# A change to a kernel

A Trainium2 kernel in Tile. Each change is traced through the code before it is run; then its result is given, and at the end why.

## The inputs

From the reference program:

~~~python
D_MODEL = 1024
BATCH = 1
SEQ = 512
DEPTH = 2
A_GROUPS = 8
A_GROUP_DIM = 64
A_WIDTH = A_GROUPS * A_GROUP_DIM
A_CHUNK = 128
B_HEADS = 8
B_HEAD_DIM = 64
B_WIDTH = B_HEADS * B_HEAD_DIM
B_BRANCHES = ((128, 1), (512, 4), (2048, 16))
B_BLOCK = 128
C_HEADS = 4
C_DK = 128
C_DV = 256
C_GATE_RANK = 16
C_TAU = 16.0
C_CHUNK = 64
D_FF = 2816
CONV_W = 3
EPS = 1e-6
NEG = -1e30
N_EVEN = (DEPTH + 1) // 2
N_ODD = DEPTH // 2
EVEN_IN = 2 * A_WIDTH + 3 * B_WIDTH
ODD_IN = 2 * C_HEADS * C_DK + 2 * C_HEADS * C_DV + C_GATE_RANK
N_HEADS_ATTN = 8
HEAD_DIM = 64
N_KV_GROUPS = 2
HEADS_PER_GROUP = N_HEADS_ATTN // N_KV_GROUPS
D_ATTN = N_HEADS_ATTN * HEAD_DIM
D_KV = N_KV_GROUPS * HEAD_DIM
D_CONV = D_MODEL - D_ATTN
CONV_WIDTH = 3
CMP_BLOCK = 32
CMP_STRIDE = 16
CMP_OVERLAP = CMP_BLOCK // CMP_STRIDE
CMP_HIDDEN = 256
SEL_BLOCK = 64
SEL_RATIO = SEL_BLOCK // CMP_STRIDE
N_SELECT = 16
WINDOW = 512
Q_BLOCK = 128
ROPE_THETA = 500000.0
ROPE_DIM = HEAD_DIM // 4
NEG_INF = -1e30
def setup_inputs(seed=0):
    out = dict(first_inputs(seed))
    for name, value in second_inputs(seed + 1).items():
        if name != "x":
            out[name + "_2"] = value
    return out
def setup_inputs(seed=0):
    import zlib
    import numpy as np
    out = dict(_drawn_inputs(seed))
    spreads = {}
    factors = {'ev_a_ln_b': 8.0,
     'ev_q_g': 5.195,
     'ev_k_g': 4.489,
     'ffn_conv_b': 4.357,
     'cmp_pe_k_2': 8.0,
     'cmp_pe_v_2': 2.941,
     'ffn2_norm_post_2': 2.714}
    for name, (base, spread) in spreads.items():
        noise = np.random.default_rng([zlib.crc32(name.encode()), seed]).standard_normal(out[name].shape)
        drawn = base * np.exp(spread * noise) if base else spread * noise
        out[name] = __import__('jax').numpy.asarray(drawn.astype(out[name].dtype))
    for name, factor in factors.items():
        out[name] = (out[name] * factor).astype(out[name].dtype)
    return out
~~~

## The kernel

This version passes the check below. Parts that the changes do not touch are left out, as marked.

~~~python
from contextlib import ExitStack
import heapq
import math
from itertools import chain
import concourse.bass as bass
import concourse.tile as tile
from concourse import mybir
F32 = mybir.dt.float32
F32R = mybir.dt.float32r
I32 = mybir.dt.int32
AF = mybir.ActivationFunctionType
ALU = mybir.AluOpType
AX = mybir.AxisListType
S = 512
D = 1024
NT = 4
KB = 8
# ... lines 18 to 20 left out
def rows(ap, n):
    return bass.AP(tensor=ap.tensor, offset=ap.offset, ap=[[0, 128], [1, n]])
HALF = [slice(0, 512), slice(512, 1024)]
def tok(t):
    return slice(t * 128, t * 128 + 128)
class Core:
    def __init__(self, ctx, tc):
# ... lines 28 to 31 left out
        self.arena = pool("arena", bufs=1)
        self.wraw = pool("wraw", bufs=2)
        self.wsp = pool("wsp", bufs=11)
        self.tmp = pool("tmp", bufs=2)
        self.tiny = pool("tiny", bufs=3)
        self.diag = pool("diag", bufs=3)
        self.psum = pool("psum", bufs=8, space=bass.MemoryType.PSUM)
# ... lines 39 to 45 stand in the diff
        heapq.heappush(self.queue, (self.clk + us, self.seq, tag, fn))
    def pop(self):
        fn = heapq.heappop(self.queue)[3]
        was, self.inside = self.inside, True
        fn()
        self.inside = was
    def tick(self):
        while not self.inside and self.queue and self.queue[0][0] <= self.clk:
            self.pop()
    def ensure(self, tag):
        while any(e[2] == tag for e in self.queue):
            self.pop()
    def flush(self):
        while self.queue:
            self.pop()
    def mm(self, out, a, b, start, stop, us=None, loose=False):
# ... lines 62 to 68 left out
    def tr(self, out, src):
        self.clk += 0.213
        self.nc.tensor.transpose(out, src, self.ident)
        self.tick()
    def mm3(self, out, a, b, start, stop):
        self.mm(out, a[0], b[0], start, False)
        self.mm(out, a[0], b[1], False, False)
        return self.mm(out, a[1], b[0], False, stop)
    def bank(self, shape=(128, 512)):
        return self.psum.tile(list(shape), F32, name="ps")
    def big(self, shape, dtype=F32, name="big"):
        return self.arena.tile(list(shape), dtype, name=name, tag="big", bufs=4)
    def mid(self, shape, dtype=F32, name="mid"):
        return self.arena.tile(list(shape), dtype, name=name, tag="mid", bufs=7)
    def small(self, n, name="sm"):
        return self.arena.tile([128, n], F32, name=name, tag="sm", bufs=1)
    def load(self, ap, shape):
        raw = self.wraw.tile(list(shape), F32, name="raw")
# ... lines 87 to 94 stand in the diff
        self.split_to(hi, lo, src)
        return hi, lo
    def rstd(self, ss, n, w, k=1.0):
        nc = self.nc
        r = self.tiny.tile([128, w], F32, name="rstd")
        nc.vector.tensor_scalar(r, ss, 1.0 / (n * k * k), EPS / (k * k), op0=ALU.mult, op1=ALU.add)
        nc.gpsimd.tensor_tensor(r, r, self.mhalf.to_broadcast([128, w]), op=ALU.pow)
        return r
    def new_xt(self):
        self.xh = self.big([128, KB, S], F32R, "xth")
# ... lines 105 to 115 stand in the diff
        nc = self.nc
        x = self.x[t]
        acc = acc or [self.bank() for _ in range(2)]
        xp = self.tmp.tile([128, D], F32, name="xn")
        ss = self.tiny.tile([128, 2], F32, name="ss2")
# ... lines 121 to 130 stand in the diff
                for j in range(4):
                    self.mm(ps[:, j], xp[:, tok(4 * b + j)], dg, True, True, us=0.213)
                put(t, b, ps)
        self.after(wait, pe, ("xt", t))
    def new_forms(self):
        self.sums = []
        self.raw4 = self.big([128, 4, 4, 256], F32, "raw4")
# ... lines 138 to 141 left out
    def put_forms(self, t, b, ps):
# ... lines 143 to 153 left out
        else:
# ... lines 155 to 163 left out
                nc.gpsimd.tensor_sub(q[1], q[1], q[3])
                form("s4", q[1])
            self.sums.append(sums)
    def need_x(self, *ts):
        for t in ts:
            self.ensure(("xt", t))
# ... lines 170 to 198 stand in the diff
        if tok_outer:
            for t in range(NT):
                self.need_x(t)
                ps = self.bank()
                for k in range(KB):
                    step(ps, t, k)
                    yield
                evac(t, ps)
        else:
            self.need_x(*range(NT))
            ps = [self.bank() for _ in range(NT)]
            for k in range(KB):
                for t in range(NT):
                    step(ps[t], t, k)
                    yield
            for t in range(NT):
                evac(t, ps[t])
    def proj_feat(self, w, c0, n, evac):
        self.need_x(*range(NT))
        raw = self.load(w[:, c0:c0 + n].rearrange("(k p) c -> p k c", p=128), (128, KB, n))
        w2 = [self.piece(raw[:, 4 * q:4 * q + 4]) for q in range(2)]
        ps = self.bank()
# ... lines 221 to 224 left out
    def ffn_weights(self, w, p):
        nc = self.nc
        raw = self.load(w[:, p * 256:p * 256 + 256].rearrange("(k p) c -> p k c", p=128), (128, KB, 256))
# ... lines 228 to 234 left out
        def rest():
# ... lines 236 to 238 left out
    def ffn(self, wg, wu, wd, finish, conv=None, late=4):
# ... lines 240 to 257 left out
        live, ahead = {}, 2
        def quad(d, j, e):
            return d[:, j].rearrange("p (a e c) -> p a e c", a=2, e=2)[:, :, e]
        def half(bank, e):
            return bank[:, 256 * e:256 * e + 256].rearrange("p (a c) -> p a c", a=2)
        def first(m):
            w, n, p = todo[m]
            r, b21, rest = self.ready.pop() if self.ready else self.ffn_weights(w, p)
# ... lines 266 to 289 left out
        def last(m):
            _, n, p = todo[m]
# ... lines 292 to 300 left out
                c = self.tmp.tile([128, 2, S], F32, name="xn")
# ... lines 302 to 325 left out
        jit = [self.mid([128, 2, 2, S], F32R, "jit") for _ in range(2)]
        def part(f):
            q = jit[f // 2 % 2][:, f % 2]
            self.split_to(q[:, 0], q[:, 1], h3[f // 8][:, f % 8])
            return q[:, 0], q[:, 1]
        self.outproj(wd, FB, part, late, finish)
    def stack_q(self, q2, t, pt):
        nc = self.nc
        for e in range(2):
            src = pt[e * 64:e * 64 + 64]
            nc.scalar.copy(q2[0:64, e::2, tok(t)], src)
            nc.vector.tensor_sub(q2[64:128, e::2, tok(t)], src, q2[0:64, e::2, tok(t)].bitcast(F32))
    def attend(self, units, mask8, srings, prings, depth=3, fill=None, share=0.0):
        nc = self.nc
        ns, np_ = len(srings), len(prings)
        def scores(m, u):
            n = max(256, (u.i + 1) * 128)
            ps = self.bank()
            self.mm(ps[:, :n], u.q, u.kh[:, :n], True, False)
            self.mm(ps[:, :n], u.q, u.kl[:, :n], False, True)
            s = srings[m % ns]
            nm = self.tiny.tile([128, 1], F32, name="nm")
            den = self.tiny.tile([128, 1], F32, name="den")
            m0 = 384 - 128 * u.i
            nc.vector.tensor_tensor_reduce(out=s[:, :n], in0=ps[:, :n], in1=mask8[:, m0:m0 + n], scale=-0.125,
                                           scalar=3e38, op0=ALU.add, op1=ALU.min, accum_out=nm)
            nc.scalar.activation(s[:, :n], s[:, :n], AF.Exp, bias=nm, scale=-1.0, accum_out=den)
            rec = self.tiny.tile([128, 1], F32, name="rec")
            nc.vector.reciprocal(rec, den)
            dg = self.diag.tile([128, 128], F32, name="dg")
            if u.gate is None:
                nc.gpsimd.tensor_scalar(dg, self.ident, rec, None, op0=ALU.mult)
            else:
                nc.gpsimd.tensor_scalar(dg, self.ident, rec, u.gate, op0=ALU.mult, op1=ALU.mult)
            return lambda: probs(m, u, s, dg)
        def probs(m, u, s, dg):
            pt = self.bank()
            for j in range(u.i + 1):
                self.mm(pt[:, tok(j)], s[:, tok(j)], dg, True, True, us=0.213)
            hi, lo = prings[m % np_]
# ... lines 366 to 368 left out
        def values(u, hi, lo):
            po = u.out()
            dst = po.tile[:64, tok(u.i)]
            with ExitStack() as st:
                if po.last is not None:
                    st.enter_context(self.tc.issue_after(po.last.ins))
                for j in range(u.i + 1):
                    vh, vl = u.v(j)
# ... lines 377 to 382 left out
        def turn():
            if s1:
                s2.append(s1.pop(0)())
            if len(s2) > 1 or not s1:
                s2.pop(0)()
            if fill is not None:
                fill(share)
        for m, u in enumerate(units):
            if u.before is not None:
                u.before()
            s1.append(scores(m, u))
            if len(s1) >= depth:
# ... lines 395 to 400 stand in the diff
        self.fresh, self.mix, self.next_w = True, None, None
    def start(self):
        self.buf = self.k.big([128, 2, D], F32, "gains")
        for e, g in enumerate((self.post, self.pre)):
            if g is not None:
                self.k.nc.sync.dma_start(self.buf[:, e], rows(g, D))
    def __call__(self, t, acc):
        k, nc = self.k, self.k.nc
        x = k.x[t]
        if self.mix is not None:
            yc, rs = self.mix
# ... lines 412 to 417 left out
        else:
            post = self.buf[:, 0]
            sq = k.tmp.tile([128, D], F32, name="xn")
            ss = k.tiny.tile([128, 2], F32, name="ss2")
            for b in range(2):
                nc.scalar.activation(sq[:, HALF[b]], acc[b], AF.Square, scale=1 / (32 * self.scale),
                                     accum_out=ss[:, b:b + 1])
            nc.vector.tensor_mul(acc[0], acc[0], post[:, HALF[0]])
            r = k.inv(ss, EPS / self.scale ** 2)
            nc.vector.tensor_mul(acc[1], acc[1], post[:, HALF[1]])
            for b in range(2):
                nc.vector.scalar_tensor_tensor(x[:, HALF[b]], acc[b], r, x[:, HALF[b]], op0=ALU.mult, op1=ALU.add)
                if self.out is not None:
                    nc.sync.dma_start(self.out[tok(t), HALF[b]], x[:, HALF[b]])
        if self.out is None:
# ... lines 433 to 439 stand in the diff
        self.tile, self.last = tile, None
class Unit:
    def __init__(self, **k):
        self.gate = self.done = self.before = None
        self.start = self.stop = True
        self.__dict__.update(k)
def go(gen):
    for _ in gen:
        pass
def even_mixer(k, p, late, finish):
    nc, tc = k.nc, k.tc
    cst = k.mid([128, 1928], F32, "cst")
    cut = {}
    at = 0
    for n, w in (("ln_g", 512), ("ln_b", 512), ("q_g", 64), ("k_g", 64)):
        cut[n] = cst[:, at:at + w]
        nc.sync.dma_start(cut[n], rows(p[n], w))
        at += w
    for n, w in (("mask8", 640), ("low", 128), ("bsT", 8)):
        cut[n] = cst[:, at:at + w]
# ... lines 460 to 470 stand in the diff
        st = k.tiny.tile([128, 6], F32, name="st")
        mv = k.tiny.tile([128, 2], F32, name="mv")
        nc.vector.bn_stats(st, g)
        nc.vector.bn_aggr(mv, st)
        r = k.rstd(mv[:, 1:2], 1.0, 1)
        nc.vector.tensor_scalar(g, g, mv[:, 0:1], r, op0=ALU.subtract, op1=ALU.mult)
        nc.vector.tensor_mul(g, g, lg)
        nc.vector.tensor_add(g, g, lb)
        k.split_to(vnh[:, t], vnl[:, t], g)
    go(k.proj_tok(p["w_in"], 512, 512, ev_v, tok_outer=True))
    wsr = k.load(p["wsT"], (128, 8, 128))
    nc.vector.tensor_mul(wsr, wsr, low.unsqueeze(1).to_broadcast([128, 8, 128]))
    ws = [k.piece(wsr[:, 4 * q:4 * q + 4]) for q in range(2)]
    def chunk(f):
        ps = k.bank((128, 2, 4, 64))
        for e in range(2):
# ... lines 487 to 500 stand in the diff
    kn = k.mid([128, NT, 8, 64], F32, "kn")
    def qk_norm(ps, g, dst):
        p3 = ps.rearrange("p (h c) -> p h c", h=8)
        sq = k.tmp.tile([128, 512], F32, name="xn")
        nc.scalar.activation(sq, ps, AF.Square)
        ss = k.tiny.tile([128, 8], F32, name="ss8")
        nc.vector.reduce_sum(ss, sq.rearrange("p (h c) -> p h c", h=8), axis=AX.X)
        r = k.rstd(ss, 64, 8)
        nc.vector.tensor_mul(dst, p3, r.unsqueeze(2).to_broadcast([128, 8, 64]))
        nc.vector.tensor_mul(dst, dst, g.unsqueeze(1).to_broadcast([128, 8, 64]))
    def ev_q(t, ps):
        qn = k.tmp.tile([128, 8, 64], F32, name="xn")
        qk_norm(ps, gq, qn)
        def pe():
            pt = k.bank((128, 4, 128))
            for j in range(4):
                k.tr(pt[:, j], qn[:, 2 * j:2 * j + 2])
            k.stack_q(q2, t, pt)
        k.after(4, pe, "q")
    go(k.proj_tok(p["w_in"], 1024, 512, ev_q))
    go(k.proj_tok(p["w_in"], 1536, 512, lambda t, ps: qk_norm(ps, gk, kn[:, t])))
    vhl = k.big([128, 2, NT, 512], F32R, "vhl")
    vh, vl = vhl[:, 0], vhl[:, 1]
# ... lines 524 to 533 stand in the diff
        def pe():
# ... lines 535 to 541 stand in the diff
        po = Bank(None)
        def out(po=po):
            if po.tile is None:
                po.tile = k.bank()
            return po
        def done(po=po, h=h):
# ... lines 548 to 554 stand in the diff
            if i == 0 and h < 7:
                u.before = lambda h=h: kf.update({h + 1: keys(h + 1)})
            if i == 2 and h < 7:
# ... lines 558 to 579 stand in the diff
    go(k.proj_tok(p["w_in"], 1024, 512, lambda t, ps: ev_v(t, ps, 0), tok_outer=True))
    b = k.mid([128, 4, S], F32, "b")
    la = k.mid([128, 4, S], F32, "la")
    ga = k.tmp.tile([16, S], F32, name="xn")
    def ev_ga(ps):
        nc.scalar.copy(ga, ps[:16])
        k.after(2, log_a, "ga")
    def log_a():
# ... lines 588 to 593 left out
        nc.scalar.activation(la, la, AF.Exp, scale=-1.0)
        nc.scalar.activation(la, la, AF.Ln, bias=1.0)
        nc.vector.tensor_sub(la, b, la)
        for h in range(4):
            for t in range(NT):
                nc.vector.tensor_tensor_scan(b[:, h, tok(t)], k.ones.to_broadcast([128, 128]), la[:, h, tok(t)], 0.0,
                                             op0=ALU.mult, op1=ALU.add)
    go(k.proj_feat(p["w_in"], 3072, 16, ev_ga))
    go(k.proj_tok(p["w_in"], 1536, 512, lambda t, ps: ev_v(t, ps, 512)))
# ... lines 603 to 726 stand in the diff
    c16 = k.const.tile([128, NT, 16], F32, name="c16")
    s16 = k.const.tile([128, NT, 16], F32, name="s16")
    pi = k.tmp.tile([128, NT], I32, name="xn")
    nc.sync.dma_start(pi, pos.rearrange("o (t p) -> p (o t)", p=128))
    wk = k.mid([128, 128], F32, "wk")
    pf, fr = wk[:, 0:NT], wk[:, 8:16]
    nc.vector.tensor_copy(pf, pi)
    nc.sync.dma_start(fr, rows(inv_freq, 8))
    ang, q, r = [wk[:, c:c + 32].rearrange("p (t f) -> p t f", t=NT) for c in (32, 64, 96)]
    nc.vector.tensor_mul(ang, pf.unsqueeze(2).to_broadcast([128, NT, 8]), fr.unsqueeze(1).to_broadcast([128, NT, 8]))
    big = 1.5 * 2.0 ** 23
    nc.vector.tensor_scalar(q, ang, 1.0 / (2 * math.pi), None, op0=ALU.mult)
    nc.vector.tensor_scalar(q, q, big, None, op0=ALU.add)
    nc.vector.tensor_scalar(q, q, -big, None, op0=ALU.add)
    rest, part = 2 * math.pi, ang
    for bits in (5, 13, 21, None):
# ... lines 743 to 745 left out
        part = r
# ... lines 747 to 755 left out
def hybrid_mixer(k, p, cs, late, finish):
    nc, tc = k.nc, k.tc
    w_in = p["w_in"]
    c16, s16 = cs
    cst = k.mid([128, 2048], F32, "cst")
    at = [0]
# ... lines 762 to 769 left out
    small = {}
    for n, sh in (("pe", (2, 16)), ("cw", (3, 4)), ("gn", (8,)), ("cm", (NT, NCMP)), ("rv", (1,)), ("causal", (640,))):
        small[n] = cell(*sh)
# ... lines 773 to 786 left out
    kk, vv = (kkt[:, 0], kkt[:, 1]), (vvt[:, 0], vvt[:, 1])
# ... lines 788 to 801 left out
    def keys(t, src, kind):
        kd = kds[count[0] % 4]
        count[0] += 1
        nc.scalar.copy(kd, src.rearrange("p (g c) -> p g c", g=2).unsqueeze(2).to_broadcast([128, 2, 2, 64]))
        rope(kd.rearrange("p g e c -> p (g e) c"), t, 4)
        def pe():
            ps = k.bank((128, 4, 128))
            for g in range(2):
                k.tr(ps[:, g], kd[:, g])
            k.split_to(kk[0][:, 2 * kind:2 * kind + 2, tok(t)], kk[1][:, 2 * kind:2 * kind + 2, tok(t)],
                       ps[:, :2])
        k.after(3, pe, ("kk", t))
    def ev_b(t, ps):
        cd = k.tmp.tile([128, 4, 2, 64], F32, name="xn")
        nc.scalar.copy(cd, ps[:, 0:256].rearrange("p (g c) -> p g c", g=4).unsqueeze(2).to_broadcast([128, 4, 2, 64]))
        def pe():
            pk = k.bank((128, 4, 128))
            for c in range(4):
                k.tr(pk[:, c], cd[:, c])
            c0 = t * 128
            nc.scalar.copy(k2[0:64, :, c0:c0 + 128], pk[0:64])
            e = 1 if t == 0 else 0
            nc.vector.tensor_copy(k2[64:128, :, c0 + e - 1:c0 + 127], pk[64:128, :, e:])
# ... lines 825 to 827 left out
    go(k.proj_tok(w_in, 512, 512, ev_b, tok_outer=True))
    flat = {}
    def flats(kind):
        f = k.tmp.tile([128, 16, 2, NCMP], F32, name="xn")
        for g in range(2):
            for u in range(2):
                src = k2[:, 2 * kind + g, 16 * u:496 + 16 * u].rearrange("p (n l e) -> p l n e", n=NCMP, l=8)
                nc.vector.tensor_add(f[:, 8 * u:8 * u + 8, g], src[:, :, :, 0],
                                     small["pe"][:, kind, 8 * u:8 * u + 8].unsqueeze(2).to_broadcast([128, 8, NCMP]))
        dst = k.mid([128, 16, 2, 2 * NCMP], F32R, "flat")
# ... lines 838 to 850 left out
    go(k.proj_tok(w_in, 1024, 280, ev_c, tok_outer=True))
    def ev_a(t, ps):
        rq = k.tmp.tile([128, 8, 64], F32, name="xn")
        nc.scalar.copy(rq, ps.rearrange("p (h c) -> p h c", h=8))
        def raw():
            pt = k.bank((128, 4, 128))
# ... lines 857 to 861 left out
        def turned():
            pt = k.bank((128, 4, 128))
            for j in range(4):
                k.tr(pt[:, j], rq[:, 2 * j:2 * j + 2])
            k.stack_q(q2, t, pt)
        k.after(1, raw, ("q", t))
    nc.gpsimd.memset(kc, 0.0)
    def hidden(kind, w1):
        ps = k.bank()
        for q in range(2):
            raw = k.load(w1[q * 1024:q * 1024 + 1024].rearrange("(l p) c -> p l c", p=128), (128, 8, 256))
# ... lines 873 to 880 left out
        h = k.tmp.tile([124, 256], F32, name="xn")
# ... lines 882 to 885 left out
        ps = k.bank((128, 2, 2, 62))
# ... lines 887 to 895 left out
        nc.scalar.activation(hu, hu, AF.Exp, scale=-2 * (2 / math.pi) ** 0.5)
# ... lines 897 to 901 left out
            hv = k.tmp.tile([128, 2, 2, 4, 32], F32, name="xn")
# ... lines 903 to 908 left out
        ps = k.bank((128, 2, NCMP))
# ... lines 910 to 921 left out
    def comp_scores(t):
        k.ensure(("q", t))
        ps = k.bank((128, 4, 128))
# ... lines 925 to 932 left out
        mx = k.tiny.tile([128, 8], F32, name="mx")
        nc.vector.reduce_max(mx, s3, axis=AX.X)
        nc.vector.tensor_sub(s3, s3, mx.unsqueeze(2).to_broadcast([128, 8, NCMP]))
        nc.scalar.activation(s3, s3, AF.Exp, scale=0.125)
# ... lines 937 to 943 left out
        def turn():
            ps = k.bank((128, 2, 128))
            for g in range(2):
                k.tr(ps[:, g], sc[:, 4 * g:4 * g + 4])
            nc.scalar.copy(pc[:, :, tok(t)], ps)
        k.after(6, turn, "pc")
    q2 = k.big([128, 8, S], F32R, "q2")
    qr = k.mid([128, 4, S], F32, "qr")
    go(k.proj_tok(w_in, 0, 512, ev_a, tok_outer=True))
    k.ensure("fl")
    def others():
        yield from hidden(0, p["w1_k"])
        yield from hidden(1, p["w1_v"])
        yield from conv_steps(k, p, small["cw"], small["gn"], w_in)
    rest = others()
    def fill(us):
        end = k.clk + us
        while k.clk < end:
            if next(rest, 0) is None:
                continue
            break
    p["sq"] = misc[:, 1536:2048]
    oT = k.mid([128, 4, S], F32, "oT")
    oq = misc[:, 1024:1536]
    pr = k.mid([128, 4, S], F32R, "pr")
    sr = k.mid([128, 4, S], F32, "sr")
    units, early = [], []
    for h in range(8):
# ... lines 972 to 977 left out
        def comp(ps, start, h=h, g=g):
            a = 32 * (h % 4)
            k.mm(ps[:64], vc[a:a + 32, g], pc[a:a + 32, g], start, True, us=0.86)
        def done(po=po, h=h, b=b, comp=comp):
            dst = oT[b:b + 64, h // 2]
# ... lines 983 to 999 left out
        for i in range(NT):
            for kind in range(2):
# ... lines 1002 to 1010 left out
                units.append(u)
    k.attend(units, causal, [sr[:, j] for j in range(4)], [(pr[:, 2 * j], pr[:, 2 * j + 1]) for j in range(2)],
             fill=fill, share=1.2)
    go(rest)
    k.flush()
    hs = k.big([128, 4, 2, S], F32R, "hs")
    ss = k.bank()
    for t in range(NT):
# ... lines 1019 to 1030 stand in the diff
    else:
        sq = k.tmp.tile([128, S], F32, name="xn")
        k.nc.scalar.activation(sq, src, AF.Square)
        k.nc.gpsimd.tensor_add(acc, acc, sq)
def conv_steps(k, p, cw, gn, w_in):
    nc = k.nc
    cv = k.mid([128, 4, S], F32, "cv")
    for f in range(4):
# ... lines 1039 to 1042 left out
        u = k.tmp.tile([128, S], F32, name="xn")
# ... lines 1044 to 1047 left out
        nc.scalar.activation(y, u, AF.Copy, scale=cw[:, 2, f:f + 1])
        for j in (1, 2):
            nc.vector.scalar_tensor_tensor(y[:, j:], u[:, :S - j], cw[:, 2 - j, f:f + 1], y[:, j:],
                                           op0=ALU.mult, op1=ALU.add)
        yield from k.proj_feat(w_in, 1304 + 128 * f, 128, lambda ps: ev(ps, "b"))
        nc.vector.tensor_mul(y, keep["b"], y)
        for e in ((), (0, 1), (2,), (3,))[f]:
            squares(k, p["sq"], cv[:, e], e == 0)
    yc = p["yc"] = k.big([128, NT, D], F32, "yc")
    hc = k.big([128, 4, 2, S], F32R, "hc")
    ws, rs = [], []
    for e in range(2):
# ... lines 1060 to 1066 stand in the diff
            k.mm(ss[:, t:t + 1], p["sq"][:, tok(t)], k.ones, True, True, us=0.06)
        rs.append(k.rstd(ss[:, 0:NT], 512, NT))
    k.after(3, norm, "cn")
    for t in range(NT):
        for b in range(2):
            ps = k.bank()
            for f in range(4):
                k.mm3(ps, (hc[:, f, 0, tok(t)], hc[:, f, 1, tok(t)]), ws[f][b], f == 0, f == 3)
# ... lines 1075 to 1098 stand in the diff
            if l % 2 == 0:
                p = {n: a["ev_" + n] for n in ("w_in", "ln_g", "ln_b", "wsT", "bsT", "q_g", "k_g", "w_out")}
                p.update(mask8=a["mask8"], low=a["low"])
                even_mixer(k, p, LATE, fin)
            else:
                p = {n: a["od_" + n] for n in ("w_in", "w_a2", "ba", "head_g", "w_out")}
                p.update(low=a["low"])
                gla_mixer(k, p, LATE, fin)
            pre = a["norm_mix_g"][l + 1] if l + 1 < DEPTH else a["ffn1_norm_pre_2"][0]
            fin = Finish(k, pre=pre, forms=l + 1 == DEPTH)
            if l + 1 == DEPTH:
                fin.next_w = a["ffn1_w_gate_2"][0]
            k.ffn(*[a["ffn_" + n][l] for n in FFN_N], fin, conv=a["ffn_conv"][l], late=LATE)
        cs = rope_tables(k, a["positions_2"], a["inv_freq"])
        for l in range(DEPTH):
            k.ffn(*[a[f"ffn1_{n}_2"][l] for n in FFN_N],
                  Finish(k, post=a["ffn1_norm_post_2"][l], scale=0.5, pre=a["mix_norm_pre_2"][l]), late=LATE)
            p = {n: a[m][l] for n, m in (("w_in", "w_in_2"), ("w1_k", "cmp_w1_k_2"), ("w2_k", "cmp_w2_k_2"),
                                         ("w1_v", "cmp_w1_v_2"), ("w2_v", "cmp_w2_v_2"), ("w_out", "w_out_2"),
                                         ("pe", "pe_2"), ("cw", "cw_2"), ("gn", "gn_2"))}
# ... lines 1119 to 1125 stand in the diff
            if not last:
                fin.next_w = a["ffn1_w_gate_2"][l + 1]
            k.ffn(*[a[f"ffn2_{n}_2"][l] for n in FFN_N], fin, late=LATE)
        k.flush()
def arrays(i):
    import numpy as np
    i = {n: np.asarray(v) for n, v in i.items()}
    a = {n: i[n] for n in ("norm_mix_g", "norm_ffn_g", "ffn_w_gate", "ffn_w_up", "ffn_w_down", "positions_2",
# ... lines 1134 to 1178 left out
~~~

## The check

Each version is built for the chip and then run in the instruction-level simulator with its race detector on. The run must end, and the outputs must be finite and agree with the reference within bounds. A version can fail by a data race, a semaphore race, a deadlock, NaN or inf, wrong values, a read of memory that it has not written, or a refusal by the build. The simulator fills memory that was never written with NaN and refuses most reads of bytes that still belong to an earlier tile. Tile gives a tile its slot at its first write; tiles of one tag take their slots in the order in which the code first writes them, while other ready work may be reordered; a deadlock over slots is found when the kernel is built.

## Change 1, to the kernel above

~~~diff
--- before.py
+++ after.py
@@ -39,7 +39,7 @@
         self.mhalf = self.const.tile([128, 1], F32, name="mhalf")
         self.nc.vector.memset(self.mhalf, -0.5)
         self.x = [self.res.tile([128, D], F32, name=f"x{t}") for t in range(NT)]
-        self.ready = []
+        self.ready, self.raws = [], []
         self.clk, self.seq, self.queue, self.inside = 0.0, 0, [], False
     def after(self, us, fn, tag=None):
         self.seq += 1
@@ -87,8 +87,9 @@
         self.nc.sync.dma_start(raw, ap)
         return raw
     def split_to(self, hi, lo, src):
-        self.nc.scalar.copy(hi, src)
+        r = self.nc.scalar.copy(hi, src)
         self.nc.vector.tensor_sub(lo, src, hi.bitcast(F32))
+        return r.ins
     def piece(self, src):
         hi = self.wsp.tile(list(src.shape), F32R, name="wh")
         lo = self.wsp.tile(list(src.shape), F32R, name="wl")
@@ -105,11 +106,11 @@
         self.xl = self.big([128, KB, S], F32R, "xtl")
     def put_x(self, t, b, ps):
         dst = (slice(None), slice(4 * b, 4 * b + 4), tok(t))
-        self.split_to(self.xh[dst], self.xl[dst], ps)
+        self.put = self.split_to(self.xh[dst], self.xl[dst], ps)
     def inv(self, ss, eps):
         nc = self.nc
         m = self.tiny.tile([128, 1], F32, name="rstd")
-        nc.vector.tensor_scalar(m, ss[:, 0:1], ss[:, 1:2], eps, op0=ALU.add, op1=ALU.add)
+        nc.gpsimd.tensor_scalar(m, ss[:, 0:1], ss[:, 1:2], eps, op0=ALU.add, op1=ALU.add)
         nc.gpsimd.tensor_tensor(m, m, self.mhalf, op=ALU.pow)
         return m
     def norm_in(self, t, g, wait, put, acc=None):
@@ -121,10 +122,10 @@
         for b in range(2):
             nc.scalar.activation(acc[b], x[:, HALF[b]], AF.Square, scale=1.0 / 32, accum_out=ss[:, b:b + 1])
         nc.gpsimd.tensor_mul(xp[:, HALF[0]], x[:, HALF[0]], g[:, HALF[0]])
-        nc.vector.tensor_mul(xp[:, HALF[1]], x[:, HALF[1]], g[:, HALF[1]])
+        self.normed = nc.vector.tensor_mul(xp[:, HALF[1]], x[:, HALF[1]], g[:, HALF[1]]).ins
         r = self.inv(ss, EPS)
         dg = self.diag.tile([128, 128], F32, name="dg")
-        self.normed = nc.vector.tensor_scalar(dg, self.ident, r, None, op0=ALU.mult).ins
+        nc.scalar.activation(dg, self.ident, AF.Copy, scale=r)
         def pe():
             for b in range(2):
                 ps = self.bank((128, 4, 128))
@@ -170,29 +171,33 @@
     def outproj(self, wd, n, part, late, finish, order=None):
         acc = [[self.bank() for _ in range(2)] for _ in range(NT)]
         hs, ws, raw = [], [], None
-        def step(t, k):
-            for b in range(2):
-                self.mm3(acc[t][b], (hs[k][0][:, tok(t)], hs[k][1][:, tok(t)]), ws[k][b], k == 0, k == n - 1)
+        def step(t, k, b):
+            self.mm3(acc[t][b], (hs[k][0][:, tok(t)], hs[k][1][:, tok(t)]), ws[k][b], k == 0, k == n - 1)
         for k in range(n):
             f = order[k] if order else k
             if k % 2 == 0:
                 raw = self.load(wd[f * 128:f * 128 + 256].rearrange("(k p) c -> p k c", p=128), (128, 2, D))
             ws.append([self.piece(raw[:, k % 2, HALF[b]]) for b in range(2)])
-            hs.append(part(f))
+            while len(hs) < min(n, k + 2):
+                hs.append(part(order[len(hs)] if order else len(hs)))
             if k < n - late:
                 for t in range(NT):
-                    step(t, k)
+                    for b in range(2):
+                        step(t, k, b)
         if finish.next_w is not None:
             self.ready.append(self.ffn_weights(finish.next_w, 0))
         finish.start()
         for t in range(NT):
-            for k in range(n - late, n):
-                step(t, k)
+            for b in range(2):
+                for k in range(n - late, n):
+                    step(t, k, b)
             finish(t, acc[t])
+    def load_rows(self, w, q, c0, n):
+        return self.load(w[q * 512:q * 512 + 512, c0:c0 + n].rearrange("(k p) c -> p k c", p=128), (128, 4, n))
     def proj_tok(self, w, c0, n, evac, tok_outer=False):
         ws = []
         for q in range(2):
-            raw = self.load(w[q * 512:q * 512 + 512, c0:c0 + n].rearrange("(k p) c -> p k c", p=128), (128, 4, n))
+            raw = self.raws.pop(0) if self.raws else self.load_rows(w, q, c0, n)
             ws += [self.piece(raw[:, r]) for r in range(4)]
         def step(ps, t, k):
             self.mm3(ps[:, :n], (self.xh[:, k, tok(t)], self.xl[:, k, tok(t)]), ws[k], k == 0, k == KB - 1)
@@ -395,6 +400,9 @@
                 turn()
         while s1 or s2:
             turn()
+def gained(k, hi, lo, src, g):
+    k.nc.scalar.activation(hi, src, AF.Copy, scale=g)
+    k.nc.vector.scalar_tensor_tensor(lo, src, g, hi.bitcast(F32), op0=ALU.mult, op1=ALU.subtract)
 class Finish:
     def __init__(self, k, post=None, scale=1.0, pre=None, out=None, forms=False):
         self.k, self.post, self.scale, self.pre, self.out, self.forms = k, post, scale, pre, out, forms
@@ -433,7 +441,7 @@
             if self.fresh:
                 (k.new_forms if self.forms else k.new_xt)()
                 self.fresh = False
-            k.norm_in(t, self.buf[:, 1], 6 if self.post is not None else 4,
+            k.norm_in(t, self.buf[:, 1], 7 if self.post is not None else 4,
                       k.put_forms if self.forms else k.put_x, acc)
 class Bank:
     def __init__(self, tile):
@@ -460,11 +468,9 @@
         nc.sync.dma_start(cut[n], p[n])
         at += w
     lg, lb, gq, gk, mask8, low, bs = (cut[n] for n in ("ln_g", "ln_b", "q_g", "k_g", "mask8", "low", "bsT"))
-    ug = k.mid([128, NT, 512], F32, "ug")
     vnh = k.mid([128, NT, 512], F32R, "vnh")
     vnl = k.mid([128, NT, 512], F32R, "vnl")
-    aT = k.mid([128, NT, 512], F32, "aT")
-    go(k.proj_tok(p["w_in"], 0, 512, lambda t, ps: nc.scalar.activation(ug[:, t], ps, AF.Gelu), tok_outer=True))
+    mx = k.mid([128, NT, 512], F32, "mx")
     def ev_v(t, ps):
         g = k.tmp.tile([128, 512], F32, name="xn")
         nc.scalar.activation(g, ps, AF.Gelu)
@@ -487,14 +493,7 @@
             g = 2 * f + e
             c = slice(g * 64, g * 64 + 64)
             k.mm3(ps[:, e], [w[:, g % 4] for w in ws[g // 4]], (vnh[:, :, c], vnl[:, :, c]), True, True)
-            nc.vector.scalar_tensor_tensor(ug[:, :, c], ps[:, e], bs[:, g:g + 1], ug[:, :, c],
-                                           op0=ALU.add, op1=ALU.mult)
-        def pe():
-            pt = k.bank()
-            for t in range(NT):
-                k.tr(pt[:, tok(t)], ug[:, t, tok(f)])
-            nc.scalar.copy(aT[:, f], pt)
-        k.after(3, pe, "a")
+            nc.vector.tensor_scalar(mx[:, :, c], ps[:, e], bs[:, g:g + 1], None, op0=ALU.add)
     for f in range(4):
         k.after(8 + 3 * f, lambda f=f: chunk(f), "a")
     q2 = k.big([128, 8, S], F32R, "q2")
@@ -524,10 +523,10 @@
     go(k.proj_tok(p["w_in"], 2048, 512, lambda t, ps: k.split_to(vh[:, t], vl[:, t], ps)))
     k.flush()
     oT = k.mid([128, NT, 512], F32, "oT")
-    khr = k.mid([128, NT, S], F32R, "khr")
-    klr = k.mid([128, NT, S], F32R, "klr")
-    srb = k.big([128, KB, S], F32, "srb")
-    prb = k.big([128, KB, S], F32R, "prb")
+    kk = k.mid([128, 2, 2, S], F32R, "kk")
+    ug = k.mid([128, NT, 512], F32, "ug")
+    sr = k.mid([128, 4, S], F32, "sr")
+    pr = k.mid([128, 4, S], F32R, "pr")
     def keys(h):
         kd = k.tmp.tile([128, NT, 2, 64], F32, name="xn")
         nc.gpsimd.tensor_copy(kd, kn[:, :, h].unsqueeze(2).to_broadcast([128, NT, 2, 64]))
@@ -535,7 +534,7 @@
             pk = k.bank()
             for t in range(NT):
                 k.tr(pk[:, tok(t)], kd[:, t])
-            k.split_to(khr[:, h % 4], klr[:, h % 4], pk)
+            k.split_to(kk[:, h % 2, 0], kk[:, h % 2, 1], pk)
         return pe
     units, kf = [], {}
     for h in range(8):
@@ -548,7 +547,7 @@
             b = (h % 2) * 64
             nc.scalar.copy(oT[b:b + 64, h // 2], po.tile[:64])
         for i in range(NT):
-            u = Unit(q=q2[:, h, tok(i)], kh=khr[:, h % 4], kl=klr[:, h % 4], i=i, out=out,
+            u = Unit(q=q2[:, h, tok(i)], kh=kk[:, h % 2, 0], kl=kk[:, h % 2, 1], i=i, out=out,
                      v=lambda j, h=h: (vh[:, j, h * 64:h * 64 + 64], vl[:, j, h * 64:h * 64 + 64]))
             if i == 3:
                 u.done = done
@@ -558,22 +557,43 @@
                 u.before = lambda h=h: kf[h + 1]()
             units.append(u)
     keys(0)()
-    k.attend(units, mask8, [srb[:, j] for j in range(8)], [(prb[:, j], prb[:, 4 + j]) for j in range(4)])
+    def mixed():
+        nc.scalar.activation(ug, ug, AF.Gelu)
+        for t in range(NT):
+            nc.vector.tensor_mul(mx[:, t], mx[:, t], ug[:, t])
+    def others():
+        yield from k.proj_tok(p["w_in"], 0, 512, lambda t, ps: nc.scalar.copy(ug[:, t], ps), tok_outer=True)
+        k.after(1, mixed, "mx")
+    rest = others()
+    def fill(us):
+        end = k.clk + us
+        while k.clk < end and next(rest, 0) is None:
+            pass
+    k.attend(units, mask8, [sr[:, j] for j in range(4)], [(pr[:, 2 * j], pr[:, 2 * j + 1]) for j in range(2)],
+             fill=fill, share=0.7)
+    go(rest)
+    k.flush()
     hs = k.big([128, 8, S], F32R, "hs")
     def part(f):
         hh, hl = hs[:, f % 4], hs[:, 4 + f % 4]
-        k.split_to(hh, hl, aT[:, f] if f < 4 else oT[:, f - 4])
+        if f < 4:
+            pt = k.bank()
+            for t in range(NT):
+                k.tr(pt[:, tok(t)], mx[:, t, tok(f)])
+            k.split_to(hh, hl, pt)
+        else:
+            k.split_to(hh, hl, oT[:, f - 4])
         return hh, hl
-    k.outproj(p["w_out"], 8, part, late, finish)
+    k.outproj(p["w_out"], 8, part, late, finish, order=[4, 5, 0, 1, 2, 3, 6, 7])
 def gla_mixer(k, p, late, finish):
     nc, tc = k.nc, k.tc
     SC = 128 ** -0.5
     v = k.big([128, NT, D], F32, "v")
     wa = k.tmp.tile([16, 512], F32, name="xn")
     nc.sync.dma_start(wa, p["w_a2"])
-    sm = k.small(4 + 16)
+    sm = k.small(4 + 48)
     bat = sm[:, 0:4]
-    dec = sm[:, 4:20].rearrange("p (h t) -> p h t", h=4)
+    dec, half, rest = [sm[:, c:c + 16].rearrange("p (h t) -> p h t", h=4) for c in (4, 20, 36)]
     nc.sync.dma_start(bat, p["ba"])
     def ev_v(t, ps, c):
         nc.scalar.copy(v[:, t, c:c + 512], ps)
@@ -603,124 +623,146 @@
     k.ensure("ga")
     qt = k.mid([128, 4, S], F32, "qt")
     kt = k.mid([128, 4, S], F32, "kt")
-    ks = k.mid([128, 4, S], F32, "ks")
-    qsh = k.mid([128, 4, S], F32R, "qsh")
-    qsl = k.mid([128, 4, S], F32R, "qsl")
     e = {}
     def exps(h):
         bh = b[:, h].rearrange("p (t c) -> p t c", t=NT)
         d = k.tmp.tile([128, NT, 128], F32, name="xn")
         d2 = k.tmp.tile([128, NT, 128], F32, name="xn")
+        mid, end = bh[:, :, 63], bh[:, :, 127]
         nc.vector.tensor_sub(d, bh, bh[:, :, 63:64].to_broadcast([128, NT, 128]))
         nc.scalar.activation(d2, d, AF.Exp, scale=-1.0 / 16)
+        nc.scalar.activation(rest[:, h], d[:, :, 127], AF.Exp, scale=1.0 / 16)
         nc.scalar.activation(d, d, AF.Exp, scale=1.0 / 16)
-        f = la[:, h].rearrange("p (t c) -> p t c", t=NT)
-        nc.vector.tensor_sub(f, bh, bh[:, :, 127:128].to_broadcast([128, NT, 128]))
-        nc.scalar.activation(f, f, AF.Exp, scale=-1.0 / 16)
-        nc.scalar.activation(bh, bh, AF.Exp, scale=1.0 / 16)
-        nc.gpsimd.tensor_copy(dec[:, h], bh[:, :, 127])
-        return d, d2, f, bh
+        nc.scalar.activation(half[:, h], mid, AF.Exp, scale=1.0 / 16)
+        nc.scalar.activation(dec[:, h], end, AF.Exp, scale=1.0 / 16)
+        return d, d2
     def ev_q(ps, h):
-        d, d2, f, bh = e[h]
-        p3 = ps.rearrange("p (t c) -> p t c", t=NT)
-        q3 = qt[:, h].rearrange("p (t c) -> p t c", t=NT)
-        nc.vector.scalar_tensor_tensor(q3, p3, SC, d, op0=ALU.mult, op1=ALU.mult)
-        nc.vector.scalar_tensor_tensor(bh, p3, SC, bh, op0=ALU.mult, op1=ALU.mult)
-        k.split_to(qsh[:, h], qsl[:, h], b[:, h])
+        nc.vector.scalar_tensor_tensor(qt[:, h].rearrange("p (t c) -> p t c", t=NT),
+                                       ps.rearrange("p (t c) -> p t c", t=NT), SC, e[h][0],
+                                       op0=ALU.mult, op1=ALU.mult)
     def ev_k(ps, h):
-        d, d2, f, bh = e[h]
-        p3 = ps.rearrange("p (t c) -> p t c", t=NT)
-        nc.vector.tensor_mul(kt[:, h].rearrange("p (t c) -> p t c", t=NT), p3, d2)
-        nc.vector.tensor_mul(ks[:, h].rearrange("p (t c) -> p t c", t=NT), p3, f)
+        nc.vector.tensor_mul(kt[:, h].rearrange("p (t c) -> p t c", t=NT),
+                             ps.rearrange("p (t c) -> p t c", t=NT), e[h][1])
     for h in range(4):
         e[h] = exps(h)
         go(k.proj_feat(p["w_in"], tok(h).start, 128, lambda ps: ev_q(ps, h)))
         go(k.proj_feat(p["w_in"], 512 + tok(h).start, 128, lambda ps: ev_k(ps, h)))
     rr = k.big([128, 2, NT, 512], F32, "r")
     r = [rr[:, c] for c in range(2)]
-    for c in range(2):
-        go(k.proj_tok(p["w_in"], 2048 + 512 * c, 512, lambda t, ps: nc.scalar.activation(r[c][:, t], ps, AF.Silu)))
-    k.flush()
-    H = k.big([128, KB * S], F32R, "H")
-    L = k.big([128, KB * S], F32R, "L")
-    stb = k.mid([128, 1408], F32, "st")
+    vq = k.mid([128, 2048], F32R, "vq")
+    vh, qs = vq[:, 0:1024], (vq[:, 1024:1536], vq[:, 1536:2048])
+    kb = k.mid([128, 2048], F32, "kp")
+    kp = kb[:, 0:1024].bitcast(F32R).rearrange("p (e c) -> p e c", e=2)
+    am = kb[:, 1024:1536].rearrange("p (h c) -> p h c", h=4)
+    nc.gpsimd.memset(am, 0.0)
+    sp = k.mid([128, 2, 2, 512], F32R, "sp")
+    state = k.mid([128, 2, 1024], F32R, "state")
+    stb = k.mid([128, 1920], F32, "st")
+    kx = stb[:, 1408:1920].rearrange("p (h c) -> p h c", h=4)
     st, hg, low = stb[:, 0:1024].rearrange("p (h c) -> p h c", h=4), stb[:, 1024:1280], stb[:, 1280:1408]
     nc.sync.dma_start(hg, rows(p["head_g"], 256))
     nc.sync.dma_start(low, p["low"])
-    cut = lambda c, n: (H[:, c:c + n], L[:, c:c + n])
+    def cols(z, t, h, n):
+        return z[0][:, n * h:n * h + n], z[1][:, n * h:n * h + n]
     def scores(t):
         ps = k.bank((128, 4, 128))
         for h in range(4):
             k.mm(ps[:, h], kt[:, h, tok(t)], qt[:, h, tok(t)], True, True, us=0.22)
-        am = k.tmp.tile([128, 4, 128], F32, name="xn")
-        nc.gpsimd.memset(am, 0.0)
         nc.vector.copy_predicated(am, low.bitcast(I32).unsqueeze(1).to_broadcast([128, 4, 128]), ps)
-        k.split_to(*[a.rearrange("p (h c) -> p h c", h=4) for a in cut(3072 + 512 * (t % 2), 512)], am)
+        k.split_to(sp[:, t % 2, 0], sp[:, t % 2, 1], am.rearrange("p h c -> p (h c)"))
+        if t:
+            for h in range(4):
+                gained(k, qs[0][:, tok(h)], qs[1][:, tok(h)], qt[:, h, tok(t)], half[:, h, t:t + 1])
     def keys(t):
-        ps = k.bank()
         for h in range(4):
-            k.tr(ps[:, tok(h)], ks[:, h, tok(t)])
-        k.split_to(*cut(1024 + 512 * (t % 2), 512), ps)
+            nc.scalar.activation(kx[:, h], kt[:, h, tok(t)], AF.Copy, scale=rest[:, h, t:t + 1])
+        def pe():
+            ps = k.bank()
+            for h in range(4):
+                k.tr(ps[:, tok(h)], kx[:, h])
+            k.split_to(kp[:, 0], kp[:, 1], ps)
+        k.after(1.5, pe, ("keys", t))
     def vals(t):
-        k.split_to(*cut(0, 1024), v[:, t])
+        k.split_to(vh, v[:, t].bitcast(F32R), v[:, t])
+    def vpart(t, h):
+        c = slice(256 * h, 256 * h + 256)
+        return vh[:, c], v[:, t, c].bitcast(F32R)
     def update(t):
+        k.ensure(("keys", t))
         for g in range(2):
             ps = k.bank((128, 2, 256))
             for h in (2 * g, 2 * g + 1):
-                c = 1024 + 512 * (t % 2) + 128 * h
-                k.mm3(ps[:, h - 2 * g], cut(c, 128), cut(256 * h, 256), True, True)
+                k.mm3(ps[:, h - 2 * g], cols((kp[:, 0], kp[:, 1]), t, h, 128), vpart(t, h), True, True)
                 if t == 0:
                     nc.vector.tensor_copy(st[:, h], ps[:, h - 2 * g])
                 else:
                     nc.vector.scalar_tensor_tensor(st[:, h], st[:, h], dec[:, h, t:t + 1], ps[:, h - 2 * g],
                                                    op0=ALU.mult, op1=ALU.add)
+        k.split_to(state[:, 0], state[:, 1], stb[:, 0:1024])
     def outs(t):
         for g in range(2):
             ps = k.bank((128, 2, 256))
             for h in (2 * g, 2 * g + 1):
                 o = ps[:, h - 2 * g]
-                c = 3072 + 512 * (t % 2) + 128 * h
-                k.mm3(o, cut(c, 128), cut(256 * h, 256), True, t == 0)
+                k.mm3(o, cols((sp[:, t % 2, 0], sp[:, t % 2, 1]), t, h, 128), vpart(t, h), True, t == 0)
                 if t:
-                    k.mm3(o, (qsh[:, h, tok(t)], qsl[:, h, tok(t)]), cut(2048 + 256 * h, 256), False, True)
+                    k.mm3(o, cols(qs, t, h, 128), cols((state[:, 0], state[:, 1]), t, h, 256), False, True)
             y = k.tmp.tile([128, 2, 256], F32, name="xn")
             ss = k.tiny.tile([128, 2], F32, name="ss2")
             for e in range(2):
                 nc.scalar.activation(y[:, e], ps[:, e], AF.Square, accum_out=ss[:, e:e + 1])
             rs = k.rstd(ss, 256, 2)
             rt = r[g][:, t].rearrange("p (e c) -> p e c", e=2)
+            z = y if (g, t) in half_done else rt
             for e in range(2):
-                nc.vector.scalar_tensor_tensor(y[:, e], ps[:, e], rs[:, e:e + 1], hg,
+                nc.vector.scalar_tensor_tensor(z[:, e], ps[:, e], rs[:, e:e + 1], hg,
                                                op0=ALU.mult, op1=ALU.mult)
+            if z is y:
+                nc.vector.tensor_mul(rt, rt, y)
+            half_done.add((g, t))
+    half_done, whole, oT = set(), [], []
+    def stage(t):
+        outs(t)
+        if t < NT - 1:
+            update(t)
+            vals(t + 1)
+            k.after(1, lambda: begin(t + 1), "begin")
+            k.after(9.5, lambda: stage(t + 1), "stage")
+        else:
+            oT.extend([k.mid([128, 4, S], F32R, "o" + n) for n in "hhll"])
+            while whole:
+                k.after(1, whole.pop(0), "turn")
+    def begin(t):
+        scores(t)
+        if t < NT - 1:
+            keys(t)
+    def ev_r(t, ps, c):
+        rt = r[c][:, t]
+        if (c, t) in half_done:
+            y = k.tmp.tile([128, 512], F32, name="xn")
+            nc.scalar.activation(y, ps, AF.Silu)
             nc.vector.tensor_mul(rt, rt, y)
-    out = {}
+        else:
+            nc.scalar.activation(rt, ps, AF.Silu)
+        half_done.add((c, t))
+        if c:
+            if oT:
+                k.after(2, lambda: turn(t), "turn")
+            else:
+                whole.append(lambda: turn(t))
     def turn(t):
-        if not out:
-            oh = k.big([128, KB, S], F32R, "oh")
-            out["h"] = [oh[:, 0:4], oh[:, 4:8]]
-            out["l"] = k.big([128, KB, S], F32R, "ol")
         for g in range(2):
             ps = k.bank((128, 4, 128))
             for j in range(4):
                 k.tr(ps[:, j], r[g][:, t, tok(j)])
-            k.split_to(out["h"][g][:, :, tok(t)], out["l"][:, 4 * g:4 * g + 4, tok(t)], ps)
-    scores(0)
-    keys(0)
+            k.split_to(oT[g][:, :, tok(t)], oT[2 + g][:, :, tok(t)], ps)
+    begin(0)
     vals(0)
-    for t in range(NT):
-        if t + 1 < NT:
-            scores(t + 1)
-            if t + 1 < NT - 1:
-                keys(t + 1)
-        outs(t)
-        if t < NT - 1:
-            update(t)
-            k.split_to(*cut(2048, 1024), stb[:, 0:1024])
-            vals(t + 1)
-        if t == NT - 1:
-            for j in range(NT):
-                turn(j)
-    k.outproj(p["w_out"], 8, lambda f: (out["h"][f // 4][:, f % 4], out["l"][:, f]), late, finish)
+    k.after(3, lambda: stage(0), "stage")
+    for c in range(2):
+        go(k.proj_tok(p["w_in"], 2048 + 512 * c, 512, lambda t, ps: ev_r(t, ps, c), tok_outer=True))
+    k.flush()
+    k.outproj(p["w_out"], 8, lambda f: (oT[f // 4][:, f % 4], oT[2 + f // 4][:, f % 4]), late, finish)
 NCMP = 31
 def rope_tables(k, pos, inv_freq):
     nc = k.nc
@@ -1019,12 +1061,9 @@
         k.mm(ss[:, t:t + 1], oq[:, tok(t)], k.ones, True, True, us=0.06)
     finish.mix = p["yc"], k.rstd(ss[:, 0:NT], 512, NT)
     def part(f):
-        gained(k, hs[:, f], oT[:, f], small["gn"][:, f:f + 1])
+        gained(k, hs[:, f, 0], hs[:, f, 1], oT[:, f], small["gn"][:, f:f + 1])
         return hs[:, f, 0], hs[:, f, 1]
     k.outproj(p["w_out"], 4, part, late, finish)
-def gained(k, dst, src, g):
-    k.nc.scalar.activation(dst[:, 0], src, AF.Copy, scale=g)
-    k.nc.vector.scalar_tensor_tensor(dst[:, 1], src, g, dst[:, 0].bitcast(F32), op0=ALU.mult, op1=ALU.subtract)
 def squares(k, acc, src, first):
     if first:
         k.nc.scalar.activation(acc, src, AF.Square)
@@ -1060,7 +1099,7 @@
         raw = k.load(p["w_out"][512 + 256 * e:768 + 256 * e].rearrange("(k p) c -> p k c", p=128), (128, 2, D))
         ws += [[k.piece(raw[:, j, HALF[b]]) for b in range(2)] for j in range(2)]
     for f in range(4):
-        gained(k, hc[:, f], cv[:, f], gn[:, 4 + f:5 + f])
+        gained(k, hc[:, f, 0], hc[:, f, 1], cv[:, f], gn[:, 4 + f:5 + f])
     def norm():
         ss = k.bank()
         for t in range(NT):
@@ -1075,24 +1114,34 @@
                 yield
             k.ensure("cn")
             nc.scalar.activation(yc[:, t, HALF[b]], ps, AF.Copy, scale=rs[0][:, t:t + 1])
-LATE = 4
+LATE = 3
 DEPTH = 2
 FFN_N = ("w_gate", "w_up", "w_down")
 def program(tc, a, out):
     with ExitStack() as ctx:
         k = Core(ctx, tc)
         nc = tc.nc
-        for t in range(NT):
-            nc.sync.dma_start(k.x[t], a["x"][t * 128:t * 128 + 128])
+        load_x = lambda t: nc.sync.dma_start(k.x[t], a["x"][t * 128:t * 128 + 128])
+        load_x(0)
         k.ident = k.const.tile([128, 128], F32, name="ident")
         nc.sync.dma_start(k.ident, a["ident"])
+        g = k.mid([128, D], F32, "g0")
+        nc.sync.dma_start(g, rows(a["norm_mix_g"][0], D))
+        for q in range(2):
+            k.raws.append(k.load_rows(a["ev_w_in"], q, 512, 512))
+            load_x(1 + q)
+        load_x(3)
         k.ones = k.const.tile([128, 1], F32, name="ones")
         nc.vector.memset(k.ones, 1.0)
-        g = k.mid([128, D], F32, "g0")
-        nc.sync.dma_start(g, rows(a["norm_mix_g"][0], D))
         k.new_xt()
-        for t in range(NT):
-            k.norm_in(t, g, 0, k.put_x)
+        def begin(t):
+            def put(_, b, ps):
+                k.put_x(t, b, ps)
+                if b and t < NT - 1:
+                    with tc.issue_after(k.put):
+                        begin(t + 1)
+            k.norm_in(t, g, 4 if t else 0, put)
+        begin(0)
         for l in range(DEPTH):
             fin = Finish(k, pre=a["norm_ffn_g"][l], forms=True)
             fin.next_w = a["ffn_w_gate"][l]
@@ -1119,7 +1168,7 @@
             p.update(cm=a["cm"], rv=a["rv"], causal=a["causal"])
             fin = Finish(k, post=a["mix_norm_post_2"][l], pre=a["ffn2_norm_pre_2"][l], forms=True)
             fin.next_w = a["ffn2_w_gate_2"][l]
-            hybrid_mixer(k, p, cs, LATE, fin)
+            hybrid_mixer(k, p, cs, 4, fin)
             last = l + 1 == DEPTH
             fin = Finish(k, post=a["ffn2_norm_post_2"][l], scale=0.5, out=out if last else None,
                          pre=None if last else a["ffn1_norm_pre_2"][l + 1], forms=True)
~~~

### Trace

1. The diff, in order.
 - Core: `raws` list added; `split_to` returns its ACT instruction; `put_x` keeps it.
 - `inv`: first op moves to gpsimd. `norm_in`: `dg` is built on ACT, and `normed` becomes the multiply.
 - `outproj`: `step` takes `b`, parts run one k ahead, and the late loop goes bank by bank.
 - `proj_tok`: may take preloaded raws. `gained` moves and takes hi and lo. Finish: delay 6 to 7.
 - even_mixer: `ug` is projected later as fill, `mx` replaces `aT`, `kk` replaces `khr`/`klr`, rings become mid tiles, `part` transposes `mx` into a new bank, and `order` is passed.
 - gla_mixer: chunk loop becomes queued stages; new mid tiles and decay columns.
 - LATE goes from 4 to 3 (hybrid stays at 4); program staggers loads and first norms.

2. `inv`: `nc.gpsimd.tensor_scalar(m, ss[:, 0:1], ss[:, 1:2], eps, ...)`. Both `m` and `ss` are `tiny` tiles in SBUF, and GpSimd is barred from PSUM. `ss` is written by two ACT accumulators before it. Tile adds the wait for that read. Legal.

3. `norm_in`: `nc.scalar.activation(dg, self.ident, AF.Copy, scale=r)`. `r` is a [128,1] SBUF pointer, a form the Trainium skill allows for the ScalarE scale. `ident` is loaded by DMA before `begin(0)` in program. Each dg row is scaled by its own r, as before. Closed.

4. `raws`: two loads with columns 512 to 1023 are pushed for q=0,1. The first `proj_tok` is now the `ev_v` one at c0=512, n=512, since the old ug projection is removed. It pops exactly two, so later calls load for themselves. `wraw` has 2 buffers and both are used. The data match.

5. `outproj` itself. For k=0 the `while len(hs) < min(n, k + 2)` makes parts 0 and 1; for k=1 part 2; for k=6 part 7; for k=7 none. The weights use `f = order[k]` and the load at even k takes rows f and f+1. The order [4,5,0,1,2,3,6,7] has pairs (4,5), (0,1), (2,3), (6,7), so the weight rows agree.

6. Does the new `part` fit the PSUM slots? `acc = [[self.bank() for _ in range(2)] for _ in range(NT)]` makes 4·2 = 8 tiles named "ps". `self.psum = pool("psum", bufs=8, ...)` gives 8 slots, which is all 8 banks of 2 KiB per partition.
 - k=0: parts f=4 and f=5 read `oT` and take no bank. Then 0 < 8-3, so `step(t, 0, b)` runs for 4 t and 2 b, and each first write takes a slot: all 8 acc tiles hold banks.
 - k=1: `part(0)` runs `pt = k.bank()` and `k.tr(pt[:, tok(t)], mx[:, t, tok(f)])`. This is a ninth live "ps" tile, whose first write stands after the eight in code.

7. Can a slot come free for that ninth tile? Each acc tile is accumulated on until k=7, and then read by `finish(t, acc[t])`. The first release thus needs `step(0, 2, b)`, which reads `hs[2]`, made by `part(0)` from `pt`. `pt` waits for an acc bank and the acc bank waits for `pt`. Could the scheduler put the transposes ahead of step 0? Tiles of one tag are first written in code order, so `pt` cannot take a slot before the eighth acc tile. Could other bank holders matter? `k.flush()` stands just before, so the queue is empty and cannot free an acc bank. The old code transposed into `aT` well before `outproj`, and its `part` took no bank. The cycle stands on every schedule.

8. Values, if that were passed. `hh, hl = hs[:, f % 4], hs[:, 4 + f % 4]`. Slots by k: 0,1,0,1,2,3,2,3. With late=3, k=5 (f=3, slot 3) is stepped only in the last loop, while part f=7 writes slot 3 at k=6. The k=5 products would therefore read f=7's activations against f=3's weights. For k=4 (f=2, slot 2), the step is issued at k=4 and f=6 is written at k=5, so that one is ordered. A second fault, finite in value.

9. Mid slots in even_mixer, with bufs=7. During `attend` the live mid tiles are cst (mask8), mx, kn (read by `keys` up to h=7), kk, sr, pr, ug and oT: eight. vnh and vnl end with the chunks. The eighth first write must wait for kn's last read at `keys(7)`, or for another release. oT's first write is in `done` of h=0, where the bank of `po` is held. Whether this alone closes a cycle depends on reordering of ready work and on unprinted lines of `attend`; it is left as possible.

10. `big` tiles in the same stretch: xh, xl, q2, vhl fill 4 slots; `hs` comes after `go(rest)` and `k.flush()`, when xh and xl have been read for the last time. That fits.

11. gla_mixer. Live mids at the loop are qt, kt, vq, kb, sp, state, stb: seven, with b and la read out after `exps` and their slots reused. The four "o" tiles come after `outs(3)` in code, when qt, kt, kb and the others have no later reader. `kp` covers bytes of 0:1024 and `am` 1024:1536 of `kb`, disjoint. `am` is zeroed once and `low` predicates the same cells each time, so the lower cells stay 0. `half` and `rest` restate exp(b63/16) and exp((b127-b63)/16) with `d[:, :, 127]` read before `d` is overwritten in place; the lines place `rest` ahead. No fault found here.

12. Ranking. The ninth PSUM tile against eight accumulators is certain on every schedule and is met while the slots are assigned at build, before any value is computed. The slot-3 overwrite would come later as wrong numbers. The forecast is that the build finds a deadlock over PSUM slots in even_mixer's `outproj`.

Verdict before the run: it deadlocks (chance of passing: 3 in 100).

### Result

The version deadlocked.

~~~text
DeadlockException: Deadlock detected!
Tile sm_6236 (needed by I-6237, InstDMACopy from kernel.py::597) is waiting for a slot of tag 'sm' (without tag= or offset=, a tile's tag is its name) of pool 'arena' (bufs=1); all of that tag's slots are held by sm_2417.
Tile ps_2050 (needed by I-2051, InstMatmult from kernel.py::71) is waiting for a slot of tag 'ps' (without tag= or offset=, a tile's tag is its name) of pool 'psum' (bufs=8); all of that tag's slots are held by ps_1996, ps_1997, ps_1998, ps_1999, ps_2000, ps_2001, ps_2002, ps_2003.
Tile raw_2488 (needed by I-2489, InstDMACopy from kernel.py::87) is waiting for a slot of tag 'raw' (without tag= or offset=, a tile's tag is its name) of pool 'wraw' (bufs=2); all of that tag's slots are held by raw_2212, raw_2232.
Tile wh_2228 (needed by I-2230, InstTensorCopy from kernel.py::90) is waiting for a slot of tag 'wh' (without tag= or offset=, a tile's tag is its name) of pool 'wsp' (bufs=11); all of that tag's slots are held by wh_2083, wh_2087, wh_2122, wh_2126, wh_2163, wh_2167, wh_2202, wh_2206, wh_2214, wh_2218, wh_2224.
If the tiles on a line above must be live at the same time, raise bufs= for their tag or give some of them another tag.
  line 1224, in kernel: with tile.TileContext(nc, schedule_with_timeline_sim=True) as tc:
~~~

## Trying a fix

Steps 6 and 7 found this: `ps_2050`, needed by I-2051 at the transpose, is the `pt` of `part(0)`; `ps_1996` to `ps_2003` are the accumulators. The `wh`, `raw` and `sm` waits lie downstream. A repair must transpose before `outproj`; plain order also cures step 8's overwrite.

~~~diff
--- before.py
+++ after.py
@@ -577,13 +577,13 @@
     def part(f):
         hh, hl = hs[:, f % 4], hs[:, 4 + f % 4]
-        if f < 4:
-            pt = k.bank()
-            for t in range(NT):
-                k.tr(pt[:, tok(t)], mx[:, t, tok(f)])
-            k.split_to(hh, hl, pt)
-        else:
+        if f >= 4:
             k.split_to(hh, hl, oT[:, f - 4])
         return hh, hl
-    k.outproj(p["w_out"], 8, part, late, finish, order=[4, 5, 0, 1, 2, 3, 6, 7])
+    for f in range(4):
+        pt = k.bank()
+        for t in range(NT):
+            k.tr(pt[:, tok(t)], mx[:, t, tok(f)])
+        k.split_to(*part(f), pt)
+    k.outproj(p["w_out"], 8, part, late, finish)
 def gla_mixer(k, p, late, finish):
     nc, tc = k.nc, k.tc
~~~

The four transposes now stand before the eight accumulators and their banks are freed by the splits, so no accumulator is needed for their release. In plain order `part(k + 1)` replaces the pair of k - 3, whose steps are already issued; `hs` still has four pairs. The SBUF total is unchanged. The main risk is the rewritten `gla_mixer`, whose seven live mid tiles fill `bufs=7` and whose slots the first deadlock kept from being tested; the count there closes. Chance of passing: 80 in 100.

The patched version was refused by the build.

~~~text
DOES NOT COMPILE: [INTERNAL_ERROR] [NCC_INLA001] Unhandled exception with message: === BIR verification failed ===
Reason: Instruction output is consumed by FP32r matmult I-7052 but is not rounded to FP32r
Instruction: I-6956
Opcode: CopyPredicated
Instruction Source: (CopyPredicated: I-6956)Source Kernel "kernel:"File "kernel.py",line 671
Output index: 0
Argument AP:
Access Pattern: [[2048,128],[1,512]]
Offset: 1024
Memory Location: {kp_6944}@SB<0,74944>(128x8192)#Internal DebugInfo: <kp_6944||[128, 2048]>
[cut]
~~~

### A second try, on top of the first

The run shows the first fault gone: scheduling ended, and the build's verifier refuses a fault of `gla_mixer` that the deadlock hid. I-6956 is the CopyPredicated into `am`, at offset 1024 and 512 wide in `kp_6944`; I-7052 is an FP32r matmult on that tile. The change put float32 `am` into columns 1024 to 1535 of `kb` and the F32R view `kp` into 0 to 1023. The ranges are disjoint, so the verifier likely goes by tile; the message is cut. A repair can keep float32 writes out of F32R operand tiles. `v` carries the same mix: `ev_v` writes it as F32 and `vpart` reads it as F32R. Columns 1024 to 2047 of `kb` hold its low part exactly, and `am` goes back to `tmp`, with no eighth mid tile.

~~~diff
--- before.py
+++ after.py
@@ -652,8 +652,7 @@
     vq = k.mid([128, 2048], F32R, "vq")
     vh, qs = vq[:, 0:1024], (vq[:, 1024:1536], vq[:, 1536:2048])
-    kb = k.mid([128, 2048], F32, "kp")
-    kp = kb[:, 0:1024].bitcast(F32R).rearrange("p (e c) -> p e c", e=2)
-    am = kb[:, 1024:1536].rearrange("p (h c) -> p h c", h=4)
-    nc.gpsimd.memset(am, 0.0)
+    kb = k.mid([128, 2048], F32R, "kp")
+    kp = kb[:, 0:1024].rearrange("p (e c) -> p e c", e=2)
+    vl = kb[:, 1024:2048]
     sp = k.mid([128, 2, 2, 512], F32R, "sp")
     state = k.mid([128, 2, 1024], F32R, "state")
@@ -669,4 +668,6 @@
         for h in range(4):
             k.mm(ps[:, h], kt[:, h, tok(t)], qt[:, h, tok(t)], True, True, us=0.22)
+        am = k.tmp.tile([128, 4, 128], F32, name="xn")
+        nc.gpsimd.memset(am, 0.0)
         nc.vector.copy_predicated(am, low.bitcast(I32).unsqueeze(1).to_broadcast([128, 4, 128]), ps)
         k.split_to(sp[:, t % 2, 0], sp[:, t % 2, 1], am.rearrange("p h c -> p (h c)"))
@@ -684,8 +685,8 @@
         k.after(1.5, pe, ("keys", t))
     def vals(t):
-        k.split_to(vh, v[:, t].bitcast(F32R), v[:, t])
+        k.split_to(vh, vl, v[:, t])
     def vpart(t, h):
         c = slice(256 * h, 256 * h + 256)
-        return vh[:, c], v[:, t, c].bitcast(F32R)
+        return vh[:, c], vl[:, c]
     def update(t):
         k.ensure(("keys", t))
~~~

`kb` is now F32R throughout, with 1024 columns for `kp` and 1024 for `vl`, and `v` is read only by the splits. The mid count stays at seven. `am` adds one short use of the two `xn` slots per chunk; it is zeroed, filled and split without waiting for a later `xn` tile, so no slot cycle is added. `vals(t + 1)` follows `update(t)`, the last reader of the old `vl`. The risk left is another refusal or a value fault behind this one. Chance of passing: 77 in 100.

The patched version passed the check.

The run confirms both patches together, in the simulator; the patched version was not run on a chip. The hoisted transposes cure the deadlock. The first try's "must" was too strict: the transposes need only come before the accumulators hold all eight banks, and hoisting them ahead of `outproj` is one way. With `am` in a float32 tile of its own and `kb` declared F32R, the refused write no longer shares a tile with the operands; no run separates these two edits. They meet the build's rule and mend no wrong value. That `v` needed mending is unproven: no run tested that hunk alone. Given up are the transposes of `mx` inside `outproj`, the order with f=4 and 5 first, the single clearing of `am`, now cleared per chunk, and the in-place low part of `v`.

## Why change 1 failed

The deciding rule for the deadlock is the slot count in the code, with tiles of one tag first written in code order: a pool whose slots are all held by open accumulators has none for a tile on which their completion depends. Before the change `aT` was transposed ahead of `outproj`, so `part` took no bank.

The second fault falls under a build rule, printed in the verifier's message: what an FP32r matmult consumes must have been written rounded to FP32r. The refused write does not overlap the columns that the products read, so the verifier appears to match by tile and not by column. Before the change the scores stood in a float32 tile of their own from `tmp`, and their two parts were split into the F32R tiles `H` and `L`, so no float32 write shared a tile with those operands.

On a chip. The build stops while the instructions are being ordered, so no program exists and nothing reaches a chip.

The trace in hindsight. The forecast of a deadlock was right. Steps 6 and 7 decided it, and both hold. Step 8's second fault follows from the code but was not run; the patched version lacks it, since in plain order each pair of `hs` is replaced only after its steps are issued. Step 9's doubt, eight mid tiles on seven slots, is settled as harmless here: the patched version keeps those tiles and its build ends. Step 11 found `kp` and `am` disjoint, which is so, and no fault in `gla_mixer`; it did not weigh that one is an F32R operand and the other float32 in the same tile, which the build refused.

To carry over. When a callback that runs inside a loop holding accumulators gains a PSUM tile, add that tile to the accumulators already open and compare with the pool's `bufs`. Check also that the operand it makes is not needed before any of them can be released. When tiles are packed together, keep float32 scratch out of a tile that F32R matmuls read, even in disjoint columns.
